# A change to a kernel

A Trainium2 kernel in raw Bass. Each change is traced through the code before it is run; then its result is given, and at the end why.

## The inputs

From the reference program:

~~~python
D_MODEL = 1024
BATCH = 1
SEQ = 512
DEPTH = 1
CHUNK = 64
QBLK = 128
N_MIXERS = 4
N_MEM = 256
ATT_HEADS = 16
ATT_HD = D_MODEL // ATT_HEADS
ML_HEADS = 4
ML_DK = D_MODEL // 2 // ML_HEADS
ML_DV = D_MODEL // ML_HEADS
GLA_HEADS = 4
GLA_DK = D_MODEL // 2 // GLA_HEADS
GLA_DV = D_MODEL // GLA_HEADS
GLA_RANK = 16
GLA_TAU = 16.0
XA_HEADS = 4
XA_HD = D_MODEL // XA_HEADS
D_FF = 2816
CONV_W = 3
DN_ALPHA = (2.0 * DEPTH) ** 0.25
DN_BETA = (8.0 * DEPTH) ** -0.25
LN_EPS = 1e-5
RMS_EPS = 1e-6
FOX_F_BIAS = 2.0
ML_F_BIAS = 3.0
SB_IN = 3 * D_MODEL
FOX_IN = 3 * D_MODEL + ATT_HEADS
ML_WIDTHS = [ML_HEADS * ML_DK, ML_HEADS * ML_DK, ML_HEADS * ML_DV, ML_HEADS * ML_DV, ML_HEADS, ML_HEADS]
GLA_WIDTHS = [GLA_HEADS * GLA_DK, GLA_HEADS * GLA_DK, GLA_HEADS * GLA_DV, GLA_HEADS * GLA_DV, GLA_RANK]
F32 = jnp.float32
DEPTH_2 = 2
N_A = DEPTH_2 // 2
N_B = DEPTH_2 - N_A
EPS = 1e-6
D_FF_2 = ((8 * D_MODEL + 3 * 256 - 1) // (3 * 256)) * 256
SSM_EXPAND = 2
CONV_W_2 = 4
def setup_inputs(seed=0):
    out = dict(first_inputs(seed))
    for name, value in second_inputs(seed + 1).items():
        if name != "x":
            out[name + "_2"] = value
    return out
def setup_inputs(seed=0):
    import zlib
    import numpy as np
    out = dict(_drawn_inputs(seed))
    spreads = {}
    factors = {'ffn_conv_b': 3.667, 'cmp_pos_k_2': 7.18}
    for name, (base, spread) in spreads.items():
        noise = np.random.default_rng([zlib.crc32(name.encode()), seed]).standard_normal(out[name].shape)
        drawn = base * np.exp(spread * noise) if base else spread * noise
        out[name] = __import__('jax').numpy.asarray(drawn.astype(out[name].dtype))
    for name, factor in factors.items():
        out[name] = (out[name] * factor).astype(out[name].dtype)
    return out
~~~

## The kernel

This version passes the check below. Parts that the changes do not touch are left out, as marked.

~~~python
from contextlib import ExitStack, contextmanager
import numpy as np
import concourse.bass as bass
from concourse import mybir
F32 = mybir.dt.float32
F32R = mybir.dt.float32r
BF16 = mybir.dt.bfloat16
ALU = mybir.AluOpType
ACT = mybir.ActivationFunctionType
AX = mybir.AxisListType
P = 128
SEQ, D = 512, 1024
TB = SEQ // P
# ... lines 14 to 19 left out
DI = 2048
SSM_H, SSM_G, HPG = 32, 4, 8
HD, ROT = 64, 16
KV, QG = 4, 4
N_CMP, CMP = 31, 32
# ... lines 25 to 28 left out
class Turns:
    def __init__(self):
        self.seen, self.turn, self.step = {}, None, {}
    def __call__(self, sem, n=1):
# ... lines 33 to 40 left out
    def loop(self, eng, count, steps):
        before = dict(self.seen)
        self.step = {s.name: n for s, n in steps.items()}
# ... lines 44 to 48 left out
        assert grown == {k: v for k, v in self.step.items() if v}, f"a turn waits for {grown}, given {self.step}"
        for k, v in grown.items():
            self.seen[k] = before.get(k, 0) + v * count
        self.step = {}
# ... lines 53 to 69 left out
    for half in range(2):
# ... lines 71 to 78 left out
def rotary_tables():
    half = ROT // 2
# ... lines 81 to 85 left out
    for head in range(2):
# ... lines 87 to 126 left out
def build(nc, a, out):
    ctx = ExitStack()
    def sem(name):
        return ctx.enter_context(nc.semaphore(name))
    LINE = 512
    top = [33 * LINE]
    def place(name, shape, dt=F32, at=None):
        size = int(np.prod(shape[1:])) * (2 if dt == BF16 else 4)
        offset = top[0] if at is None else at
        if at is None:
            top[0] += -(-size // 32) * 32
        return nc.alloc_sbuf_tensor_at(name, shape, dt, offset=offset)
# ... lines 139 to 145 left out
    ident = place("ident", [P, P])
    ident_b = place("ident_b", [P, P], BF16)
    strict_b = place("strict_b", [P, P], BF16)
    causal_b = place("causal_b", [P, P], BF16)
# ... lines 150 to 156 left out
    causal6 = place("causal6", [P, 6 * P])
# ... lines 158 to 174 left out
    ARENA = top[0]
# ... lines 176 to 187 left out
    CAUSAL = 1280
# ... lines 189 to 202 left out
    bct = place("bct", [P, 8, SEQ], at=ARENA)
    tok = place("tok", [P, SSM_G, TB, 512], at=ARENA + 16384)
    yh = place("yh", [P, DI // P, SEQ], F32R, at=ARENA + 16384)
    zt = place("zt", [P, DI // P, SEQ], at=ARENA + 49152)
# ... lines 207 to 213 stand in the diff
    pick = place("pick", [P, SSM_H], F32R, at=o); o += 128
    share = place("share", [P, P], at=o); o += 512
    eps_c = place("eps_c", [P, 1], at=o); o += 32
    assert o <= arena_end, (o, arena_end)
    o = ACTS
    decay = place("decay", [P, 4, CAUSAL], at=o); o += 4 * CAUSAL * 4
    cbm = place("cbm", [P, 2, CAUSAL], at=o); o += 2 * CAUSAL * 4
    assert o <= ACTS + 32768
    wdt = place("wdt", [P, KC, SSM_H], at=WIDE + 8192 - 1024)
    o = WIDE
    dt = place("dt", [P, TB, SSM_H], at=o); o += 512
    dt_e = place("dt_e", [P, TB, SSM_H], at=o); o += 512
    dta = place("dta", [P, TB, SSM_H], at=o); o += 512
    acs = place("acs", [P, TB, 2, SSM_H], at=o); o += 1024
    neg_acs = place("neg_acs", [P, TB, SSM_H], at=o); o += 512
    heads = place("heads", [P, 3, SSM_H], at=o); o += 384
# ... lines 230 to 281 left out
    T_STRIPS = {3: 0, 2: 512, 0: 896, 1: 1024}
# ... lines 283 to 286 left out
    ps = ctx.enter_context(nc.psum_tensor("ps", [P, 8, 512], F32))
# ... lines 288 to 347 left out
    acs_turned = sem("acs_turned")
    acs_hi = sem("acs_hi")
    acs_lo = sem("acs_lo")
    heads_in = sem("heads_in")
    a_ready = sem("a_ready")
    cb_ready = sem("cb_ready")
    cb_out = sem("cb_out")
    acs_rows = sem("acs_rows")
# ... lines 356 to 361 stand in the diff
    squares_in = sem("squares_in")
    squares_out = sem("squares_out")
    group_root = sem("group_root")
    y_full = sem("y_full")
# ... lines 366 to 425 left out
    C_SCB, C_SNORM = 216, 240
# ... lines 427 to 429 left out
    def feature_units(w, c0):
        v = w.rearrange("(k p) c -> p k c", p=P)
        return lambda i: v[:, :, bass.ds(c0 + 256 * i, 256)]
    def token_units(w, c0, k0, nk):
        v = w.rearrange("(k p) c -> p k c", p=P)
        return lambda i: v[:, k0:k0 + nk, bass.ds(c0 + 512 * i, 512)]
    UNITS = (((0, 0),), ((1, 0),), ((0, 1), (0, 3)), ((1, 1), (1, 3)), ((0, 2), (1, 2)))
# ... lines 437 to 440 left out
    def pair_cols(hd, sb):
        return 512 * unit_of(hd, sb) + unit_cols(hd, sb)
    W_OFF = {0: 0, 1: 512, 3: 896, 2: 1024}
    def keys_of(sb):
        return SEQ - P * sb
    D_OFF = {0: 0, 1: 512, 3: 896, 2: 1024}
    def decay_strip(slot, kb):
        bank, c0 = [(3 * slot, 0), (3 * slot + 1, 0), (3 * slot + 2, 0), (3 * slot + 1, 384)][kb]
        return bank, c0, D_OFF[kb], SEQ - P * kb
    HEAD_PAIRS = SSM_H // 2
    ROW_USERS = []
    for pair in range(HEAD_PAIRS):
        if pair == 0:
            ROW_USERS.append(("cb", 0))
        elif pair % 4 == 3 and pair // 4 + 1 < SSM_G:
            ROW_USERS.append(("cb", pair // 4 + 1))
        ROW_USERS += [("head", 2 * pair), ("head", 2 * pair + 1)]
    SLOT_OF = {user: n % 2 for n, user in enumerate(ROW_USERS)}
    engines = ExitStack()
    block = engines.enter_context(nc.Block())
    @block.sync
    def _(sp_q):
        turns = Turns()
        parity = [0]
        def load(source, n=2048):
            slot = parity[0] % 2
# ... lines 467 to 469 left out
            sp_q.dma_start(raw[:, slot, 0:n].rearrange("p (k c) -> p k c", k=k), source) \
                .then_inc(raw_full[slot], 16)
        def feature_loads(pairs, w, c0):
            with turns.loop(sp_q, pairs, {unit_ready: 2}) as i:
                for u in range(2):
                    load(feature_units(w, c0)(2 * i + u))
        def token_loads(halves, w, c0, kc=KC):
# ... lines 477 to 534 left out
    def _(pe):
# ... lines 536 to 608 left out
        def to_features(src, blocks=TB, chunks=KC, ready=None):
            for t in range(blocks):
# ... lines 611 to 615 left out
                for j in range(chunks // 4):
                    pe.wait_ge(turned_free, turns(turned_free))
                    bank = 4 + (t * (chunks // 4) + j) % 4
# ... lines 619 to 622 left out
        def stick_breaking():
            def score(bank, pair, hd, sb, start):
                half, c0 = slice(HD * hd, HD * hd + HD), unit_cols(hd, sb)
                return nc.tensor.matmul(ps[:, bank, c0:c0 + keys_of(sb)], k_t[half, pair, P * sb:P * sb + P],
                                        q_t[half, pair, P * sb:SEQ], start=start, stop=False,
                                        skip_group_check=True)
            def mask(bank, hd, sb):
                c0 = unit_cols(hd, sb)
                return nc.tensor.matmul(ps[:, bank, c0:c0 + P], ident_b[:], strict_b[:], start=False, stop=False,
                                        skip_group_check=True)
# ... lines 633 to 654 left out
            def sums(bank, members):
                for part in (sp_h, sp_l):
                    for hd, sb in members:
                        c0, n = unit_cols(hd, sb), keys_of(sb)
                        for j in range(sb, TB):
                            nj, off = keys_of(j), pair_cols(hd, j)
                            last = nc.tensor.matmul(ps[:, bank, c0 + n - nj:c0 + n],
                                                    (neg_suffix if j == sb else neg_ones)[:], part[:, off:off + nj],
                                                    start=False, stop=part is sp_l and j == TB - 1,
                                                    skip_group_check=True)
# ... lines 665 to 676 left out
            def tail_units(pair):
# ... lines 678 to 687 left out
                bank = bank_of(pair, 4)
# ... lines 689 to 695 left out
            def values(pair):
                pe.wait_ge(o_free, 2 + pair)
                pe.wait_ge(w_ready, 5 * pair + 5)
                for sb in range(TB):
                    for hd in range(2):
                        half, c0 = slice(HD * hd, HD * hd + HD), P * pair + HD * hd
# ... lines 702 to 718 left out
        def cross_attention():
            banks_out()
            turns_out()
            def head_scores(hd):
                for t in range(TB):
                    bank = 2 * (hd % 2) + t // 2
# ... lines 725 to 853 left out
        def compressed_weights():
            for side in range(2):
                half = slice(HD * side, HD * side + HD)
                for tb in range(TB):
                    for c in range(KC):
                        c0 = CMP * (KC * (tb % 2) + c)
# ... lines 860 to 871 left out
        def nsa_attention():
            def job_scores(n, g):
                hd, w = query_head(n), n % 2
                for tb in T_STRIPS:
                    if n:
                        pe.wait_ge(n_exps, turns(n_exps))
                    for part, k in enumerate((kdup_l, kdup_h)):
                        nc.tensor.matmul(ps[:, tb, 0:P * tb + P], q_st[:, hd, P * tb:P * tb + P],
                                         k[:, KV * w + g, 0:P * tb + P], start=part == 0, stop=False,
                                         skip_group_check=True)
                    nc.tensor.matmul(ps[:, tb, P * tb:P * tb + P], ident_b[:], causal_b[:], start=False, stop=True,
                                     skip_group_check=True).then_inc(n_scores, 1)
# ... lines 884 to 893 left out
            def pair_outputs(pair, g):
                nc.tensor.matmul(ps[:, 6 + pair, :], vb_g[:, P * pair:P * pair + P], pct[:, g, :], start=False,
                                 stop=True, skip_group_check=True).then_inc(n_outs, 1)
            with turns.loop(pe, KV, {q_in[0]: 64, q_in[1]: 64, v_in: 2, n_exps: 32, n_diag: 8, n_lo: 24,
# ... lines 898 to 900 left out
                for n in range(2 * QG):
# ... lines 902 to 917 left out
                    for r, blocks in enumerate(ROUNDS):
                        if r == 2:
                            pe.wait_ge(n_lo, turns.turn * 24 + turns.seen.get("n_lo", 0) + 1)
                        for b, (sb, tb) in enumerate(blocks):
                            off = T_STRIPS[tb] + P * sb
# ... lines 923 to 936 left out
        def gates_and_sums():
# ... lines 938 to 952 left out
            upper, ones = causal6[:, 0:P], causal6[:, P:2 * P]
            for t in range(TB):
                o = ps[:, 5, SSM_H * t:SSM_H * t + SSM_H]
                if t % 2:
                    nc.tensor.matmul(o, ones, dta[:, t - 1, :], start=True, stop=False, skip_group_check=True)
                nc.tensor.matmul(o, upper, dta[:, t, :], start=t % 2 == 0, stop=True, skip_group_check=True)
            for t in range(2):
                last = nc.tensor.matmul(ps[:, 5, P:P + SSM_H], ones, dta[:, t, :], start=t == 0, stop=t == 1,
                                        skip_group_check=True)
            last.then_inc(acs_ready, 1)
            feature_turn(acth, actl)
            pe.wait_ge(acs_out, 1)
            for t in range(TB):
                last = nc.tensor.transpose(ps[0:2 * SSM_H, 7, P * t:P * t + P],
                                           acs[:, t, :, :].rearrange("p n h -> p (n h)"), ident[:])
            last.then_inc(acs_turned, 1)
            feature_turn(acth, actl)
        def row_slot_free(n):
            if n >= 2:
                kind, k = ROW_USERS[n - 2]
                if kind == "cb":
                    pe.wait_ge(cb_out, k + 1)
                else:
                    pe.wait_ge(decay_exp, k + 1)
        def group_products(g):
            n = ROW_USERS.index(("cb", g))
            row_slot_free(n)
            for kb in (0, 1, 3, 2):
                bank, c0, _, w = decay_strip(n % 2, kb)
                last = nc.tensor.matmul(ps[:, bank, c0:c0 + w], bct[:, g, P * kb:P * kb + P],
                                        bct[:, 4 + g, P * kb:SEQ], start=kb != 3, stop=True, skip_group_check=True)
            last.then_inc(cb_ready, 1)
        def head_rows(hd):
            n = ROW_USERS.index(("head", hd))
# ... lines 987 to 1000 stand in the diff
            for kb in range(TB):
                for part in range(2):
                    for side in range(2):
                        hd, half = 2 * pair + side, slice(HD * side, HD * side + HD)
# ... lines 1005 to 1011 stand in the diff
                                                    start=False, stop=kb == TB - 1, skip_group_check=True)
            last.then_inc(pair_y, 1)
        def sum_squares(c):
# ... lines 1015 to 1021 stand in the diff
            pe.wait_ge(bc_copied, 8)
            banks_out()
            group_products(0)
            for hd in range(4):
                head_rows(hd)
            for pair in range(HEAD_PAIRS):
                ahead = pair + 2
                if ahead < HEAD_PAIRS:
                    if ("cb", ahead // 4 + 1) in SLOT_OF and ahead % 4 == 3:
                        group_products(ahead // 4 + 1)
                    head_rows(2 * ahead)
                    head_rows(2 * ahead + 1)
                pair_output(pair)
                if pair >= 2:
                    sum_squares(pair - 2)
            sum_squares(HEAD_PAIRS - 2)
        def ssm_out():
# ... lines 1039 to 1043 left out
            pe.wait_ge(decay_exp, SSM_H)
# ... lines 1045 to 1110 left out
    def _(act):
        turns = Turns()
        def split(slot):
            act.wait_ge(raw_full[slot], turns(raw_full[slot], 16))
            nc.scalar.activation(whi[:, slot, :], raw[:, slot, :], ACT.Copy).then_inc(hi_ready, 1)
# ... lines 1116 to 1130 left out
        def turned_his(dst, blocks=TB, chunks=KC):
# ... lines 1132 to 1138 left out
        def modulated_block(hi, t, gain, shift, chunks=KC):
            for j in range(chunks // 4):
# ... lines 1141 to 1155 left out
                nc.scalar.activation(hi[:, 4 * j:4 * j + 4, P * t:P * t + P],
                                     temporary.rearrange("p (c q) -> p c q", c=4), ACT.Copy).then_inc(turned_hi, 1)
# ... lines 1158 to 1170 left out
        def load_gb(n):
            act.dma_start(gb[:, 0, :], a["ln_g"][0:1, n, :].to_broadcast([P, D])).then_inc(gb_in, 16)
            act.dma_start(gb[:, 1, :], a["ln_b"][0:1, n, :].to_broadcast([P, D])).then_inc(gb_in, 16)
        def stick_breaking():
            PARTS = (slice(0, 1024), slice(1024, PAIR_COLS))
            def exponentials(pair):
                for n, c in enumerate(PARTS):
                    act.wait_ge(capped, 2 * pair + n + 1)
                    nc.scalar.activation(sp[:, pair % 2, c], sp[:, pair % 2, c], ACT.Exp).then_inc(act_step, 1)
# ... lines 1180 to 1184 left out
            def weights(pair, u):
                act.wait_ge(o_ready, pair)
                act.wait_ge(logw_ready, 5 * pair + u + 1)
                bank = 5 + (5 * pair + u) % 2
                if u < 4:
                    off = W_OFF[UNITS[u][0][1]]
# ... lines 1191 to 1198 left out
            for pair in range(KC + 1):
# ... lines 1200 to 1206 left out
                if pair:
                    act.wait_ge(o_ready, pair)
                    nc.scalar.activation(acth[:, pair - 1, :], ps[:, 7, :], ACT.Copy).then_inc(evac_hi, 1)
# ... lines 1210 to 1212 left out
        def cross_attention():
            def exps(hd):
                act.wait_ge(score_max, hd + 1)
                for t in range(TB):
                    nc.scalar.activation(px[:, hd % 2, t, :],
                                         ps[:, 2 * (hd % 2) + t // 2, MEM * (t % 2):MEM * (t % 2) + MEM], ACT.Exp,
                                         bias=small[:, 4 * (hd % 2) + t:4 * (hd % 2) + t + 1],
# ... lines 1220 to 1222 left out
            for hd in range(XA_HEADS):
                if hd + 1 < XA_HEADS:
                    exps(hd + 1)
                for m in range(MB):
                    act.wait_ge(probs_turned, 2 * hd + m + 1)
                    nc.scalar.activation(pxt[:, m, :], ps[:, 4 + m, :], ACT.Copy).then_inc(probs_copied, 1)
                for c in range(2):
                    act.wait_ge(heads_out, 2 * hd + c + 1)
                    nc.scalar.activation(acth[:, 2 * hd + c, :], ps[:, 6 + c, :], ACT.Copy).then_inc(evac_hi, 1)
        def conv_ffn():
            with turns.loop(act, FC // 2, PAIR | {hid_ready: 2, conv_done: 4, hid_value: 2}) as i:
# ... lines 1234 to 1247 left out
                for j in range(2):
                    act.wait_ge(hid_value, HID0 + turns(hid_value))
                    nc.scalar.activation(hid_h[:, 2 * i + j, :], conv_t[:, j, :], ACT.Copy).then_inc(evac_hi, 1)
                act.wait_ge(hid_ready, turns(hid_ready, 2))
        def branch_copies(kc, last=False, branch=branch, following=None):
# ... lines 1253 to 1267 left out
        def load_gain(name, layer):
            act.dma_start(gb[:, 1, :], a[name][layer:layer + 1, :].to_broadcast([P, D])).then_inc(gb_in, 16)
        def modulation(gain, shift):
            return (lambda c: gains[:, gain, c:c + 1]), (lambda c: modv[:, shift + c:shift + c + 1])
        def gated_ffn(layer, last=False, following=None):
            with turns.loop(act, FC // 2, PAIR | {hid_ready: 2, hid_value: 2}) as i:
# ... lines 1274 to 1279 left out
                for j in range(2):
                    act.wait_ge(hid_value, HID0 + turns(hid_value))
                    nc.scalar.activation(hid_h[:, 2 * i + j, :], conv_t[:, j, :], ACT.Copy).then_inc(evac_hi, 1)
# ... lines 1283 to 1285 left out
        def conv_pairs(pairs, first, to_tokens):
            with turns.loop(act, pairs, PAIR | {conv_done: 4, tok_turned: 4 * to_tokens}) as i:
                for u in range(2):
                    for j in range(2):
# ... lines 1290 to 1292 left out
                        nc.scalar.activation(conv4[:, b, :], ps[:, b, :], ACT.Identity,
                                             scale=cols[:, bass.ds(C_SCW + 72 + c, 1)],
                                             bias=cols[:, bass.ds(C_SCB + c, 1)]).then_inc(taps, 1)
# ... lines 1296 to 1307 left out
        def mamba():
# ... lines 1309 to 1311 left out
            for n, name in enumerate(("ssm_dt_bias_2", "ssm_a_log_2", "ssm_d_2")):
                act.dma_start(heads[:, n, :], a[name].to_broadcast([P, SSM_H])).then_inc(heads_in, 16)
# ... lines 1314 to 1318 left out
            nc.scalar.activation(wdt_h[:], wdt[:], ACT.Copy).then_inc(wdt_hi, 1)
            act.wait_ge(heads_in, 48)
            nc.scalar.activation(heads[:, 1, :], heads[:, 1, :], ACT.Exp).then_inc(a_ready, 1)
            act.wait_ge(dt_raw, 1)
            act.wait_ge(wdt_lo, 1)
            nc.scalar.activation(dt_t[0:SSM_H, :], ps[0:SSM_H, 4, :], ACT.Copy).then_inc(dt_kept, 1)
            for i in range(4):
                for u in range(2):
                    for j in range(2):
                        act.wait_ge(marks, turns(marks))
                        nc.scalar.activation(zt[:, 4 * i + 2 * u + j, :], ps[:, 2 * u + j, :], ACT.Silu) \
                            .then_inc(bank_free, 1)
                    split(u)
                    if (i, u) == (1, 0):
                        act.wait_ge(dt_cap, 1)
                        nc.scalar.activation(dt_e[:], dt_e[:], ACT.Exp).then_inc(act_step, 1)
                        act.wait_ge(act_step, turns(act_step))
                        nc.scalar.activation(dt_e[:], dt_e[:], ACT.Ln, bias=1.0).then_inc(dt_log, 1)
                    if (i, u) == (3, 0):
                        act.wait_ge(acs_turned, 1)
                        nc.scalar.activation(acs_t[0:2 * SSM_H, :], ps[0:2 * SSM_H, 7, :], ACT.Copy).then_inc(acs_hi, 1)
        def scan():
            def group_copies(g):
                n = ROW_USERS.index(("cb", g))
                act.wait_ge(cb_ready, g + 1)
                if g >= 2:
                    act.wait_ge(mixed, HPG * (g - 1))
                for kb, w in ((0, 512), (1, 512), (2, 256)):
                    bank, c0, off, _ = decay_strip(n % 2, kb)
                    last = nc.scalar.activation(cbm[:, g % 2, off:off + w], ps[:, bank, c0:c0 + w], ACT.Copy)
                last.then_inc(cb_out, 1)
            def head_decay(hd):
                n = ROW_USERS.index(("head", hd))
                act.wait_ge(acs_rows, hd + 1)
                if hd >= 4:
                    act.wait_ge(pair_y, hd // 2 - 1)
                for kb in range(TB):
                    bank, c0, off, w = decay_strip(n % 2, kb)
                    last = nc.scalar.activation(decay[:, hd % 4, off:off + w], ps[:, bank, c0:c0 + w], ACT.Exp,
                                                bias=neg_acs[:, kb, hd:hd + 1])
# ... lines 1359 to 1367 stand in the diff
                    act.wait_ge(y_full, 4 * g)
                nc.scalar.activation(group_rstd[:], ps[:, 7, :], ACT.Ln, bias=eps_c[:]).then_inc(squares_out, 1)
                act.wait_ge(squares_out, g + 1)
                nc.scalar.activation(group_rstd[:], group_rstd[:], ACT.Exp, scale=-0.5).then_inc(group_root, 1)
            def high(c):
                act.wait_ge(y_full, c + 1)
                nc.scalar.activation(yh[:, c, :], zt[:, c, :], ACT.Copy).then_inc(y_hi, 1)
            act.wait_ge(acs_lo, 1)
            act.wait_ge(bc_copied, 8)
            highs = {}
            for g in range(SSM_G):
                highs[4 * g + 8] = (4 * g,)
                highs[4 * g + 9] = (4 * g + 1, 4 * g + 2)
                highs[4 * g + 10] = (4 * g + 3,)
            for step in range(HEAD_PAIRS + 7):
                if step < HEAD_PAIRS:
                    if step == 0:
                        group_copies(0)
                    elif ("cb", step // 4 + 1) in SLOT_OF and step % 4 == 3:
                        group_copies(step // 4 + 1)
                    head_decay(2 * step)
                    head_decay(2 * step + 1)
                if 2 <= step < HEAD_PAIRS + 2:
                    square(step - 2)
                if step % 4 == 3 and step >= 7:
                    root(step // 4 - 1)
                for c in highs.get(step, ()):
                    high(c)
        def rotated_out(dst, banks):
            for b in range(banks):
                act.wait_ge(rot_ready, turns(rot_ready))
                n = turns.seen["rot_ready"] - 1
                nc.scalar.activation(dst[:, b, :], ps[:, 4 + n % 4, :], ACT.Copy).then_inc(rot_hi, 1)
        def compression():
            for w in range(2):
                act.wait_ge(dup_free, KV * w + KV)
                nc.scalar.activation(kcph[:, w, :, :], kcp[:, w, :, :], ACT.Copy).then_inc(blocks_hi, 1)
# ... lines 1405 to 1417 left out
        def nsa_attention():
            def job_exps(n):
                for tb, off in T_STRIPS.items():
                    act.wait_ge(n_max, turns(n_max))
                    w = P * tb + P
                    nc.scalar.activation(pn[:, n % 2, off:off + w], ps[:, tb, 0:w], ACT.Exp,
                                         bias=nst[:, n % 2, 0, tb:tb + 1],
                                         accum_out=nst[:, n % 2, 1, tb:tb + 1]).then_inc(n_exps, 1)
            with turns.loop(act, KV, {n_max: 32, n_turned: 24, n_outs: 2}) as g:
                job_exps(0)
                for n in range(2 * QG):
                    if n + 1 < 2 * QG:
                        job_exps(n + 1)
                    for r, blocks in enumerate(ROUNDS):
                        act.wait_ge(n_turned, turns(n_turned))
                        w = P * len(blocks)
                        nc.scalar.activation(pnt_h[:, 512 * r:512 * r + w], ps[:, 4 + (3 * n + r) % 2, 0:w],
                                             ACT.Copy).then_inc(n_hi, 1)
# ... lines 1436 to 1440 left out
        act.dma_start(ident[:], a["c_ident"]).then_inc(ident_in, 16)
        act.dma_start(suffix_in[:], a["c_neg_suffix"]).then_inc(params, 16)
        act.dma_start(causal6[:], a["c_causal6"]).then_inc(params, 16)
# ... lines 1444 to 1451 left out
        nc.scalar.activation(cols[:], ps[:, 4, :], ACT.Copy).then_inc(turned_hi, 1)
# ... lines 1453 to 1486 left out
        for twice in range(2):
            act.dma_start(w2k[:, :, twice, :], a["cmp_w2_k_2"].rearrange("(k p) c -> p k c", p=P)).then_inc(nsa_in, 16)
# ... lines 1489 to 1492 left out
        for t in range(TB):
            act.wait_ge(marks, turns(marks))
            nc.scalar.activation(v_h[:, t, :], ps[:, t, :], ACT.Copy).then_inc(v_hi, 1)
# ... lines 1496 to 1500 left out
        nc.scalar.activation(w_gate_h[:], w_gate[:], ACT.Copy).then_inc(gate_hi, 1)
# ... lines 1502 to 1505 left out
        nc.scalar.activation(pc[:], pc[:], ACT.Exp).then_inc(c_exps, 1)
        act.wait_ge(gates_raw, 1)
        act.wait_ge(gate_lo, 1)
        nc.scalar.activation(gates_t[0:48, :], ps[0:48, 4, :], ACT.Copy).then_inc(gates_kept, 1)
# ... lines 1510 to 1512 left out
        for g in range(KV):
            act.wait_ge(c_turned, g + 1)
            nc.scalar.activation(pct[:, g, :], ps[:, 4 + g, :], ACT.Copy).then_inc(c_copied, 1)
# ... lines 1516 to 1519 left out
        gated_ffn(1, last=True)
    @block.vector
    def _(dve):
# ... lines 1523 to 1576 left out
        def turned_los(dst, hi, blocks=TB, chunks=KC):
# ... lines 1578 to 1661 left out
        def cross_attention():
# ... lines 1663 to 1673 left out
            def normalise(hd):
# ... lines 1675 to 1678 left out
                nc.vector.tensor_tensor(px[:, hd % 2, :, :], px[:, hd % 2, :, :],
                                        small[:, 24 + b:28 + b].unsqueeze(2).to_broadcast([P, TB, MEM]),
                                        ALU.mult).then_inc(probs_normed, 1)
# ... lines 1682 to 1778 left out
        def gated_ffn(gate, last=False):
# ... lines 1780 to 1793 left out
        def conv_pairs(pairs, first):
            with turns.loop(dve, pairs, {hi_ready: 2, taps: 4, dve_step: 8, marks: 4}) as i:
                turns(marks, 4)
                for u in range(2):
                    for tap, shift in ((2, 1), (1, 2), (0, 3)):
                        for j in range(2):
# ... lines 1800 to 1803 left out
                            last = nc.vector.scalar_tensor_tensor(
                                out=x, in0=ps[:, b, 0:SEQ - shift],
                                scalar=cols[:, bass.ds(C_SCW + 24 * tap + 4 * i + (first + b), 1)], in1=x,
                                op0=ALU.mult, op1=ALU.add)
# ... lines 1808 to 1811 left out
                        split(0)
                split(1)
        def gates_and_sums():
            nc.vector.memset(share[:], 1.0 / 512)
# ... lines 1816 to 1821 stand in the diff
            split(1)
            dve.wait_ge(dt_turned, 1)
            stored(nc.vector.tensor_tensor(dt[:], ps[:, 6, 0:P].rearrange("p (t h) -> p t h", t=TB),
                                           heads[:, 0:1, :].to_broadcast([P, TB, SSM_H]), ALU.add))
# ... lines 1826 to 1829 left out
            nc.vector.tensor_tensor(dta[:], dt[:], heads[:, 1:2, :].to_broadcast([P, TB, SSM_H]), ALU.mult) \
# ... lines 1831 to 1835 left out
            stored(nc.vector.tensor_tensor(acs[:, 0:2, 0, :], acs[:, 0:2, 0, :],
                                           ps[:, 5:6, P:P + SSM_H].to_broadcast([P, 2, SSM_H]), ALU.subtract))
            nc.vector.tensor_scalar(neg_acs[:], acs[:, :, 0, :], -1.0, None, ALU.mult)
# ... lines 1839 to 1843 left out
            low = slice(SSM_H, 2 * SSM_H)
            lo_part(acs_t[low, :], ps[low, 7, :], acs_t[low, :]).then_inc(acs_lo, 1)
            split(1)
            turns(marks, 16)
# ... lines 1848 to 1860 stand in the diff
            def full(c):
                dve.wait_ge(group_root, c // 4 + 1)
                nc.vector.scalar_tensor_tensor(out=zt[:, c, :], in0=zt[:, c, :],
                                               scalar=cols[:, C_SNORM + c:C_SNORM + c + 1], in1=group_rstd[:],
                                               op0=ALU.mult, op1=ALU.mult).then_inc(y_full, 1)
            def low(c):
                dve.wait_ge(y_hi, c + 1)
                lo_part(yl[:, c, :], zt[:, c, :], yh[:, c, :]).then_inc(y_lo, 1)
            later = {}
            for g in range(SSM_G):
                for step, what, n in ((7, full, 4 * g), (8, full, 4 * g + 1), (8, full, 4 * g + 2),
                                      (9, full, 4 * g + 3), (9, low, 4 * g), (10, low, 4 * g + 1),
                                      (10, low, 4 * g + 2), (11, low, 4 * g + 3)):
                    later.setdefault(4 * g + step, []).append((what, n))
            for step in range(HEAD_PAIRS + 8):
                if step < HEAD_PAIRS:
                    if step % 4 == 0:
                        dve.wait_ge(cb_out, step // 4 + 1)
                    mix(2 * step)
                    mix(2 * step + 1)
                if 1 <= step < HEAD_PAIRS + 1:
                    gate(step - 1)
                for what, n in later.get(step, ()):
                    what(n)
        def rotate(src, chunks, outputs, hi, lo, table):
            def split_out(c):
                for n in range(outputs * c, outputs * c + outputs):
                    dve.wait_ge(rot_hi, turns(rot_hi))
                    bank = 4 + (turns.seen["rot_hi"] - 1) % 4
                    lo_part(lo[:, n, :], ps[:, bank, :], hi[:, n, :]).then_inc(rot_free, 1)
            for c in range(chunks):
                if c >= 2:
                    split_out(c - 2)
                for n in range(2):
                    nc.vector.tensor_tensor(rot_t[:, c % 2, n, :], src[:, c, :], table[:, n, :], ALU.mult) \
# ... lines 1896 to 1928 left out
        def compressed_weights():
# ... lines 1930 to 1952 left out
            nc.vector.tensor_tensor(pc[:], pc[:], wide(3), ALU.mult).then_inc(c_probs, 1)
# ... lines 1954 to 2001 left out
        nc.vector.tensor_copy(ident_b[:], ident[:]).then_inc(set_up, 1)
        nc.vector.tensor_scalar(neg_ones[:], ident[:], 0.0, -1.0, ALU.mult, ALU.add).then_inc(set_up, 1)
# ... lines 2004 to 2075 left out
        gated_ffn(88, last=True)
    @block.gpsimd
    def _(pool):
# ... lines 2079 to 2095 left out
                for u in range(units):
                    pool.wait_ge(mod_acc, turns(mod_acc))
                    pool.dma_start(mraw[:, u % 2, :, :], v[:, :, bass.ds(256 * units * i + 256 * (first + u), 256)]) \
                        .then_inc(mod_raw[u % 2], 16)
        def scan():
            pool.wait_ge(heads_in, 48)
            pool.wait_ge(acs_lo, 1)
# ... lines 2103 to 2111 stand in the diff
        pool.wait_ge(pool_step, turns(pool_step))
        nc.gpsimd.memset(strict_b[:], 0.0).then_inc(pool_step, 1)
        pool.wait_ge(pool_step, turns(pool_step))
        nc.gpsimd.affine_select(out=strict_b[:], in_=strict_b[:], pattern=[[1, P]], compare_op=ALU.is_gt, fill=NEG,
                                base=0, channel_multiplier=-1).then_inc(set_up, 1)
        nc.gpsimd.memset(causal_b[:], 0.0).then_inc(pool_step, 1)
        pool.wait_ge(pool_step, turns(pool_step))
        nc.gpsimd.affine_select(out=causal_b[:], in_=causal_b[:], pattern=[[-1, P]], compare_op=ALU.is_ge, fill=NEG,
# ... lines 2120 to 2122 left out
        for pair in range(KC):
# ... lines 2124 to 2136 left out
        for kind in range(2):
            for j in range(4):
                pool.wait_ge(convolved, 16 + 4 * kind + j + 1)
                nc.gpsimd.tensor_copy(bct[:, 4 * kind + j, :], conv4[:, j, :]).then_inc(bc_copied, 1)
# ... lines 2141 to 2151 left out
        with turns.loop(pool, KV, {n_taken: 2, v_in: 2, n_diag: 8, n_fac: 8}) as g:
            for n in range(2 * QG):
                if n == 0:
# ... lines 2155 to 2157 left out
                    nc.gpsimd.tensor_copy(v_st[:, :, :, :, 1, :].rearrange("p s t w c -> p (s t) w c"),
                                          v_hl[:].rearrange("p s t (w c) -> p (s t) w c", w=2)
                                          [:, :, :, bass.ds(HD * g, HD)]).then_inc(v_in, 1)
# ... lines 2161 to 2176 left out
def kernel(**inputs):
# ... lines 2178 to 2183 left out
    for name, array in given.items():
        arrays[f"in_{name}"] = array
        dram[name] = nc.dram_tensor(f"in_{name}", array.shape, mybir.dt.from_np(array.dtype),
                                    kind="ExternalInput").ap()
# ... lines 2188 to 2191 left out
~~~

## The check

Each version is built for the chip and then run in the instruction-level simulator with its race detector on. The run must end, and the outputs must be finite and agree with the reference within bounds. A version can fail by a data race, a semaphore race, a deadlock, NaN or inf, wrong values, a read of memory that it has not written, or a refusal by the build. The simulator fills memory that was never written with NaN and refuses most reads of bytes that still belong to an earlier tile.

## Change 1, to the kernel above

~~~diff
--- before.py
+++ after.py
@@ -207,7 +207,8 @@
     yl = place("yl", [P, DI // P, SEQ], F32R, at=ARENA + 49152)
     o = ARENA + 81920
     conv4 = place("conv4", [P, 4, SEQ], at=o)
-    sq = place("sq", [P, 4, SEQ], at=o); o += 8192
+    sq = place("sq", [P, 2, SEQ], at=o)
+    xdt = place("xdt", [P, 2, TB, P], at=o + 4096); o += 8192
     group_rstd = place("group_rstd", [P, SEQ], at=o); o += 2048
     skip = place("skip", [P, 2, 2, P], at=o); o += 2048
     acs_t = place("acs_t", [P, SEQ], F32R, at=o); o += 2048
@@ -356,6 +357,7 @@
     decay_exp = sem("decay_exp")
     mixed = sem("mixed")
     skip_ready = sem("skip_ready")
+    xdt_ready = sem("xdt_ready")
     pair_y = sem("pair_y")
     y_gated = sem("y_gated")
     y_squared = sem("y_squared")
@@ -987,14 +989,18 @@
             row_slot_free(n)
             for kb in (0, 1, 3, 2):
                 bank, c0, _, w = decay_strip(n % 2, kb)
-                nc.tensor.matmul(ps[:, bank, c0:c0 + w], pick[0:2 * SSM_H, hd:hd + 1].to_broadcast([2 * SSM_H, P]),
-                                 acs_t[0:2 * SSM_H, P * kb:SEQ], start=kb != 3, stop=False, skip_group_check=True)
-                last = nc.tensor.matmul(ps[:, bank, c0:c0 + P], causal_b[:], ident_b[:], start=False, stop=True,
-                                        skip_group_check=True)
+                nc.tensor.matmul(ps[:, bank, c0:c0 + w], pick[:, hd:hd + 1].to_broadcast([P, P]), acs_t[:, P * kb:SEQ],
+                                 start=kb != 3, stop=False, skip_group_check=True)
+            for kb, twice in ((0, 1), (1, 2), (2, 1)):
+                bank, c0, _, w = decay_strip(n % 2, kb)
+                blocks = ps[:, bank, :].rearrange("p (b c) -> p b c", c=P)[:, 0:1 + 3 * (twice - 1):3, :]
+                last = nc.tensor.matmul(blocks, causal_b[:], ident_b[:].unsqueeze(1).to_broadcast([P, twice, P]),
+                                        start=False, stop=True, skip_group_check=True)
             last.then_inc(acs_rows, 1)
         def pair_output(pair):
             g, bank = pair // 4, 6
             pe.wait_ge(skip_ready, pair + 1)
+            pe.wait_ge(xdt_ready, pair + 1)
             pe.wait_ge(mixed, 2 * pair + 2)
             if pair:
                 pe.wait_ge(y_gated, pair)
@@ -1005,7 +1011,7 @@
                         x = tok[:, g, kb, HD * (hd % HPG):HD * (hd % HPG) + HD]
                         off, n = D_OFF[kb], SEQ - P * kb
                         if part == 0:
-                            nc.tensor.matmul(ps[half, bank, P * kb:SEQ], x, decay[:, hd % 4, off:off + n],
+                            nc.tensor.matmul(ps[half, bank, P * kb:SEQ], xdt[:, pair % 2, kb, half], decay[:, hd % 4, off:off + n],
                                              start=kb == 0, stop=False, skip_group_check=True)
                         else:
                             last = nc.tensor.matmul(ps[half, bank, P * kb:P * kb + P], x, skip[:, pair % 2, side, :],
@@ -1015,7 +1021,7 @@
             pe.wait_ge(y_squared, c + 1)
             if c % 4 == 0 and c:
                 pe.wait_ge(squares_out, c // 4)
-            nc.tensor.matmul(ps[:, 7, :], share[:], sq[:, c % 4, :], start=c % 4 == 0, stop=c % 4 == 3,
+            nc.tensor.matmul(ps[:, 7, :], share[:], sq[:, c % 2, :], start=c % 4 == 0, stop=c % 4 == 3,
                              skip_group_check=True).then_inc(squares_in, 1)
         def scan():
             pe.wait_ge(acs_lo, 1)
@@ -1359,9 +1365,9 @@
                 last.then_inc(decay_exp, 1)
             def square(c):
                 act.wait_ge(y_gated, c + 1)
-                if c >= 4:
-                    act.wait_ge(squares_in, c - 3)
-                nc.scalar.activation(sq[:, c % 4, :], zt[:, c, :], ACT.Square).then_inc(y_squared, 1)
+                if c >= 2:
+                    act.wait_ge(squares_in, c - 1)
+                nc.scalar.activation(sq[:, c % 2, :], zt[:, c, :], ACT.Square).then_inc(y_squared, 1)
             def root(g):
                 act.wait_ge(squares_in, 4 * g + 4)
                 if g:
@@ -1816,6 +1822,8 @@
             nc.vector.memset(eps_c[:], RMS_EPS)
             nc.vector.tensor_copy(pick[0:SSM_H, :], ident[0:SSM_H, 0:SSM_H])
             nc.vector.tensor_copy(pick[SSM_H:2 * SSM_H, :], ident[SSM_H:2 * SSM_H, SSM_H:2 * SSM_H])
+            nc.vector.tensor_copy(pick[2 * SSM_H:P, :], ident[2 * SSM_H:P, 0:SSM_H])
+            nc.vector.tensor_scalar(acs_t[2 * SSM_H:P, :], causal6[2 * SSM_H:P, 0:SEQ], 0.0, None, ALU.mult)
             dve.wait_ge(a_ready, 1)
             nc.vector.tensor_scalar(heads[:, 1, :], heads[:, 1, :], -1.0, None, ALU.mult)
             split(0)
@@ -1848,13 +1856,8 @@
         def scan():
             def mix(hd):
                 dve.wait_ge(decay_exp, hd + 1)
-                for kb in range(TB):
-                    off, n = D_OFF[kb], SEQ - P * kb
-                    x = decay[:, hd % 4, off:off + n]
-                    last = nc.vector.scalar_tensor_tensor(out=x, in0=x, scalar=dt[:, kb, hd:hd + 1],
-                                                          in1=cbm[:, (hd // HPG) % 2, off:off + n],
-                                                          op0=ALU.mult, op1=ALU.mult)
-                last.then_inc(mixed, 1)
+                x = decay[:, hd % 4, :]
+                nc.vector.tensor_tensor(x, x, cbm[:, (hd // HPG) % 2, :], ALU.mult).then_inc(mixed, 1)
             def gate(c):
                 dve.wait_ge(pair_y, c + 1)
                 nc.vector.tensor_tensor(zt[:, c, :], ps[:, 6, :], zt[:, c, :], ALU.mult).then_inc(y_gated, 1)
@@ -2103,9 +2106,15 @@
             for pair in range(HEAD_PAIRS):
                 if pair >= 2:
                     pool.wait_ge(pair_y, pair - 1)
+                heads_of = slice(2 * pair, 2 * pair + 2)
                 nc.gpsimd.tensor_tensor(skip[:, pair % 2, :, :], ident[:].unsqueeze(1).to_broadcast([P, 2, P]),
-                                        heads[:, 2, 2 * pair:2 * pair + 2].unsqueeze(2).to_broadcast([P, 2, P]),
+                                        heads[:, 2, heads_of].unsqueeze(2).to_broadcast([P, 2, P]),
                                         ALU.mult).then_inc(skip_ready, 1)
+                c0 = P * (pair % 4)
+                nc.gpsimd.tensor_tensor(xdt[:, pair % 2, :, :].rearrange("p t (h d) -> p t h d", h=2),
+                                        tok[:, pair // 4, :, c0:c0 + P].rearrange("p t (h d) -> p t h d", h=2),
+                                        dt[:, :, heads_of].unsqueeze(3).to_broadcast([P, TB, 2, HD]),
+                                        ALU.mult).then_inc(xdt_ready, 1)
         nc.gpsimd.memset(x_in[96:P, 2:4, :], 0.0).then_inc(pool_step, 1)
         pool.wait_ge(pool_step, turns(pool_step))
         nc.gpsimd.memset(neg_half[:], -0.5).then_inc(pool_step, 1)
~~~

### Trace

**Step 1. The diff in order.**
- Placement: `sq` goes from 4 slots to 2 at `o`; new `xdt` `[P, 2, TB, P]` sits at `o + 4096`; `conv4` keeps the same 8192 bytes.
- New semaphore `xdt_ready`.
- `head_rows`: row matmuls contract over 128 partitions of `pick` and `acs_t`; the four mask matmuls become three, one writing two column blocks.
- `pair_output`: new wait on `xdt_ready`; part 0 takes `xdt` instead of `tok` as stationary operand.
- `sum_squares` and `square`: slot `c % 2`, wait `squares_in >= c - 1`.
- `gates_and_sums`: zero fill of `pick` and `acs_t` rows 64 to 127.
- `mix`: one `tensor_tensor` over 1280 columns, no `dt`.
- Pool `scan`: a second product per pair writes `xdt` from `tok` and `dt`.

**Step 2. Bytes of `sq` and `xdt`.** `sq` holds 2·512·4 = 4096 bytes and `xdt` holds 2·4·128·4 = 4096, so the two fill the 8192 exactly and `group_rstd` does not move. `xdt` overlays `conv4[:, 2:4, :]`. Could Pool overwrite `conv4` while it is read? Pool's own reads are the `bct` copies, printed ahead of its remaining body; the call line of `scan` is left out. The PE transposes of `conv4` precede `gates_and_sums`, and Pool waits `acs_lo`. That increment follows ACT's `acs_hi`, which follows PE's `acs_turned`. The Trainium skill says matmuls complete in program order and that the ACT and DVE queues are strict FIFO, so the chain covers the older readers.

**Step 3. Operands of the Pool product.** At pair 0, `c0 = 0`, group 0, heads 0:2. The output is `[P, 4, 2, 64]`, `tok[:, 0, :, 0:128]` splits to the same shape, and `dt[:, :, 0:2].unsqueeze(3)` broadcasts to it with steps 32, 1, 0. That is three free dimensions, the number the skill's 3-D patterns for this operation give. All operands are SBUF and fp32. At pair 5, `c0 = 128`, group 1, heads 10 and 11; PE's head 10 uses tok column `64 * (10 % 8) = 128`. At pair 15, `c0 = 384`, group 3. The two mappings agree.

**Step 4. Who writes `dt` and `tok` first?** DVE writes `dt`, then `dta` from it, and later increments `acs_lo`. `tok` is evacuated before that, in the convolution stage. Does anything overwrite `tok` too early? `yh` starts at the same address, and chunk `4g + j` lies in tok group `g`. ACT's `high(4g)` waits `y_full >= 4g + 1`, which follows `group_root`, `squares_in >= 4g + 4`, the gate of pair `4g + 3` and its `pair_y`. PE reached that only past `pe.wait_ge(xdt_ready, pair + 1)`. So Pool's read is over by then. The same wait finishes Pool's `dt` reads before the last pair's output.

**Step 5. Reuse of `xdt` slots.** Pairs 0 and 1 write freely. Pair 2 writes slot 0 after `pool.wait_ge(pair_y, 1)`, meaning pair 0's matmuls completed. Pair 15 writes slot 1 after `pair_y >= 14`, so pair 13 is done. The wait stands before both Pool products. `pair_output(p)` waits `xdt_ready >= p + 1`, incremented once per pair by Pool alone. No cycle appears: Pool at pair p needs only pair p−2.

**Step 6. Squares with two slots.** `square(2)` waits `squares_in >= 1`, so `sum_squares(0)` has read slot 0. `square(15)` waits 14, meaning `sum_squares(13)`, also slot 1. Can this deadlock? At ACT step s, `square(s-2)` already needs `y_gated >= s - 1`, hence `pair_output(s-2)`. The new need, `sum_squares(s-4)`, is PE's next item after it. That item needs `y_squared >= s - 3`, given at ACT step s−2, and for `c % 4 == 0` needs `squares_out >= c // 4`.

For c = 4, s = 8: `root(0)` runs at ACT step 7, before step 8. Within step 7, `square(5)` needs `squares_in >= 4`, from `sum_squares(3)` in PE iteration 5. That iteration first issues `group_products(2)` and `head_rows(14)`, `head_rows(15)`; the last waits `cb_out >= 3`, set at the start of ACT step 7, and the others wait for decays of step 6. For the end, s = 17: `sum_squares(13)` follows `pair_output(15)` in iteration 15. The order is acyclic.

**Step 7. Contraction over 128 rows.** Are rows 64 to 127 finite? `pick[64:128, :]` copies `ident[64:128, 0:32]`, which is all zeros; `acs_t[64:128, :]` is `causal6` times 0.0. `causal6[:, 0:P]` and the next block feed matmuls as `upper` and `ones`; the constants behind the remaining columns are not printed, but zero times any finite number is zero. DVE's wait for `params` is in left-out lines. Starts are partition 64 with 64 rows for both operands, so quadrants agree. Writes precede `acs_lo`, which PE awaits in `scan`; the later writers touch rows 0:64 only.

**Step 8. Mask matmuls.** For slot 0, kb 0 gives bank 0 and slice `0:1:3`, one block. kb 1 gives bank 1 and slice `0:4:3`, blocks 0 and 3, columns 0:128 and 384:512; these are the diagonals of kb 1 and kb 3. kb 2 gives bank 2, block 0. Slot 1 uses banks 3 to 5 alike. The moving operand is `[P, 2, 128]`, matching the output, 256 columns inside one bank. In bank 1 the kb 1 matmul has start set and kb 3 does not; the latter finds clear bits and overwrites, and the mask then adds, by the skill's `has_written` rule. `acs_rows` rides on the last matmul, and matmuls complete in order.

**Step 9. The merged `mix`.** Strips are 0:512, 512:896, 896:1024 and 1024:1280, all written by `head_decay`. `group_copies` writes cbm 0:512, 512:1024, 1024:1280; its middle copy carries kb 3 from column 384. The flat product thus pairs equal strips and reads no unwritten byte. `dt` belongs to the key token, which is the contracted partition, so moving it to the stationary operand keeps the sum. Part 1 still takes raw `tok` with `skip`, so the D term receives no `dt`. `decay_exp` and `cb_out` waits remain, and `mixed` still rises once per head, as `group_copies` expects with `HPG * (g - 1)`.

**Step 10. Weighing.** No fault is found. The riskiest access is Pool's new read of `tok`, under later `yh` writes, and its `xdt` slots; `pe.wait_ge(xdt_ready, pair + 1)` and `pool.wait_ge(pair_y, pair - 1)` close these. What remains is hidden lines, chiefly the DVE wait behind `causal6` and the earlier occupants of the arena. The forecast is that the version should pass.

Verdict before the run: it passes the check (chance of passing: 86 in 100).

### Result

The version passed the check. It also gave the right result on a Trainium2 chip.

## Why change 1 passed

A near version produced NaN or inf:

~~~text
NonfiniteError: dt.float32@ps_set+1536:[[4096, 128], [1, 512]]_acted has 4 nonfinite elements, 0.006103515625%
~~~

From that version to this one (the hunks that bear on the fault; 7 others are left out):

~~~diff
--- before.py
+++ after.py
@@ -970,30 +970,39 @@
             last.then_inc(acs_turned, 1)
             feature_turn(acth, actl)
-        def row_bank(user):
-            n = ROW_USERS.index(user)
-            if n >= ROW_BANKS:
-                kind, k = ROW_USERS[n - ROW_BANKS]
-                pe.wait_ge(cb_out if kind == "cb" else decay_exp, k + 1)
-            return ROW_BANK[user]
+        def row_slot_free(n):
+            if n >= 2:
+                kind, k = ROW_USERS[n - 2]
+                if kind == "cb":
+                    pe.wait_ge(cb_out, k + 1)
+                else:
+                    pe.wait_ge(decay_exp, k + 1)
         def group_products(g):
-            for part, strips in enumerate(CB_PARTS):
-                bank, c0 = row_bank(("cb", 3 * g + part)), 0
-                for kb in strips:
-                    w = SEQ - P * kb
-                    last = nc.tensor.matmul(ps[:, bank, c0:c0 + w], bct[:, g, P * kb:P * kb + P],
-                                            bct[:, 4 + g, P * kb:SEQ], start=c0 == 0, stop=True, skip_group_check=True)
-                    c0 += w
-                last.then_inc(cb_ready, 1)
+            n = ROW_USERS.index(("cb", g))
+            row_slot_free(n)
+            for kb in (0, 1, 3, 2):
+                bank, c0, _, w = decay_strip(n % 2, kb)
+                last = nc.tensor.matmul(ps[:, bank, c0:c0 + w], bct[:, g, P * kb:P * kb + P],
+                                        bct[:, 4 + g, P * kb:SEQ], start=kb != 3, stop=True, skip_group_check=True)
+            last.then_inc(cb_ready, 1)
         def head_rows(hd):
-            bank = row_bank(("head", hd))
-            nc.tensor.matmul(ps[:, bank, :], pick[:, hd:hd + 1].to_broadcast([P, P]), acs_t[:], start=True, stop=True) \
-                .then_inc(acs_rows, 1)
+            n = ROW_USERS.index(("head", hd))
+            row_slot_free(n)
+            for kb in (0, 1, 3, 2):
+                bank, c0, _, w = decay_strip(n % 2, kb)
+                nc.tensor.matmul(ps[:, bank, c0:c0 + w], pick[:, hd:hd + 1].to_broadcast([P, P]), acs_t[:, P * kb:SEQ],
+                                 start=kb != 3, stop=False, skip_group_check=True)
+            for kb, twice in ((0, 1), (1, 2), (2, 1)):
+                bank, c0, _, w = decay_strip(n % 2, kb)
+                blocks = ps[:, bank, :].rearrange("p (b c) -> p b c", c=P)[:, 0:1 + 3 * (twice - 1):3, :]
+                last = nc.tensor.matmul(blocks, causal_b[:], ident_b[:].unsqueeze(1).to_broadcast([P, twice, P]),
+                                        start=False, stop=True, skip_group_check=True)
+            last.then_inc(acs_rows, 1)
         def pair_output(pair):
-            g, bank = pair // 4, 4 + pair % 2
+            g, bank = pair // 4, 6
             pe.wait_ge(skip_ready, pair + 1)
             pe.wait_ge(xdt_ready, pair + 1)
             pe.wait_ge(mixed, 2 * pair + 2)
-            if pair >= 2:
-                pe.wait_ge(y_gated, pair - 1)
+            if pair:
+                pe.wait_ge(y_gated, pair)
             for kb in range(TB):
                 for part in range(2):
@@ -1337,19 +1346,21 @@
         def scan():
             def group_copies(g):
+                n = ROW_USERS.index(("cb", g))
+                act.wait_ge(cb_ready, g + 1)
                 if g >= 2:
                     act.wait_ge(mixed, HPG * (g - 1))
-                for part, strips in enumerate(CB_PARTS):
-                    act.wait_ge(cb_ready, 3 * g + part + 1)
-                    off, w = D_OFF[strips[0]], sum(SEQ - P * kb for kb in strips)
-                    nc.scalar.activation(cbm[:, g % 2, off:off + w], ps[:, ROW_BANK["cb", 3 * g + part], 0:w],
-                                         ACT.Copy).then_inc(cb_out, 1)
+                for kb, w in ((0, 512), (1, 512), (2, 256)):
+                    bank, c0, off, _ = decay_strip(n % 2, kb)
+                    last = nc.scalar.activation(cbm[:, g % 2, off:off + w], ps[:, bank, c0:c0 + w], ACT.Copy)
+                last.then_inc(cb_out, 1)
             def head_decay(hd):
+                n = ROW_USERS.index(("head", hd))
                 act.wait_ge(acs_rows, hd + 1)
                 if hd >= 4:
                     act.wait_ge(pair_y, hd // 2 - 1)
                 for kb in range(TB):
-                    off, w = D_OFF[kb], SEQ - P * kb
-                    last = nc.scalar.activation(decay[:, hd % 4, off:off + w], ps[:, ROW_BANK["head", hd], P * kb:SEQ],
-                                                ACT.Exp, bias=neg_acs[:, kb, hd:hd + 1])
+                    bank, c0, off, w = decay_strip(n % 2, kb)
+                    last = nc.scalar.activation(decay[:, hd % 4, off:off + w], ps[:, bank, c0:c0 + w], ACT.Exp,
+                                                bias=neg_acs[:, kb, hd:hd + 1])
                 last.then_inc(decay_exp, 1)
             def square(c):
@@ -1847,9 +1858,8 @@
                 dve.wait_ge(decay_exp, hd + 1)
                 x = decay[:, hd % 4, :]
-                nc.vector.scalar_tensor_tensor(out=x, in0=x, scalar=1.0, in1=cbm[:, (hd // HPG) % 2, :],
-                                               op0=ALU.min, op1=ALU.mult).then_inc(mixed, 1)
+                nc.vector.tensor_tensor(x, x, cbm[:, (hd // HPG) % 2, :], ALU.mult).then_inc(mixed, 1)
             def gate(c):
                 dve.wait_ge(pair_y, c + 1)
-                nc.vector.tensor_tensor(zt[:, c, :], ps[:, 4 + c % 2, :], zt[:, c, :], ALU.mult).then_inc(y_gated, 1)
+                nc.vector.tensor_tensor(zt[:, c, :], ps[:, 6, :], zt[:, c, :], ALU.mult).then_inc(y_gated, 1)
             def full(c):
                 dve.wait_ge(group_root, c // 4 + 1)
@@ -2094,15 +2104,5 @@
             pool.wait_ge(heads_in, 48)
             pool.wait_ge(acs_lo, 1)
-            def group_mask(g):
-                pool.wait_ge(cb_out, 3 * g + 3)
-                for kb in range(TB):
-                    x = cbm[:, g % 2, D_OFF[kb]:D_OFF[kb] + P]
-                    last = nc.gpsimd.tensor_tensor(x, x, causal6[:, 0:P], ALU.mult)
-                last.then_inc(cb_masked, 1)
             for pair in range(HEAD_PAIRS):
-                if pair == 0:
-                    group_mask(0)
-                elif pair % 4 == 3 and pair // 4 + 1 < SSM_G:
-                    group_mask(pair // 4 + 1)
                 if pair >= 2:
                     pool.wait_ge(pair_y, pair - 1)
~~~

The delicate point is the exponential in `head_decay`. Its argument is a query's running sum plus `neg_acs` of the key. In the 128-column diagonal block of each strip, queries earlier than the key can give a large positive argument. The change rewrites the mask that deals with this.

In the near version `head_rows` was one `pick` matmul with no mask. `Exp` saw raw differences, and causality came afterwards, through `scalar=1.0 ... op0=ALU.min` in `mix` and Pool's `group_mask` on `cbm`. The message names `ps_set+1536`, bank 3 at 512 fp32 per bank, 512 wide and `_acted`. It counts 4 nonfinite elements of 128·512 = 65,536. That fits the `kb` 0 `Exp` of a head in bank 3, likely head 0 if the three `cb` parts of group 0 stand before it in that version's `ROW_USERS`, which is not printed. The later `min` could not help, because the activation's own result was refused.

Here `matmul(blocks, causal_b[:], ident_b[:].unsqueeze(1)...)` adds `NEG` in the diagonal blocks, at the queries earlier than the key, before `Exp`. The merged form reaches all four: `0:1 + 3 * (twice - 1):3` gives blocks 0 and 3 of the middle bank, columns 0 and 384, where `decay_strip` puts strips 1 and 3. The skill's `has_written` rule makes `start=False` add there. That an unmasked `Exp` can overflow follows from the code; that nonfinite values arose and were refused, from the message. The near version on a chip: not run.

The trace in hindsight. Step 8 decided it. It placed the doubled mask on blocks 0 and 3 of the middle bank, "the diagonals of kb 1 and kb 3", and checked that it accumulates. It did not say what the mask is for, that an unmasked `Exp` overflows, and step 10 ranked the `tok` read and `xdt` slots as riskiest instead. Step 6's counts hold: head 15 takes the slot of group 2, so it waits `cb_out` at 3. Steps 2, 4 and 7 leaned on left-out lines (Pool's `scan` call, the earlier `conv4` and `tok` accesses, the `params` wait). The simulator pass shows no race or nonfinite value there in that run; the separate chip run was also right.

To carry over. When a change rewrites a causal mask ahead of an exponential, check that every diagonal block still gets its negative fill before the activation reads it; a clamp or zero mask after `Exp` leaves the overflow for this check to refuse.
